# A change to a kernel

A Trainium2 kernel in Tile. Each change is traced through the code before it is run; then its result is given, and at the end why.

## The inputs

From the reference program:

~~~python
D_MODEL = 1024
BATCH = 1
SEQ = 128
DEPTH = 2
DEC_BATCH = 1
DEC_SEQ = 512
PAST_LEN = 256
GRID_W = 64
EPS = 1e-6
N_EVEN = (DEPTH + 1) // 2
N_ODD = DEPTH // 2
SSD_HEADS = 16
SSD_HEAD_DIM = 64
D_SSD = SSD_HEADS * SSD_HEAD_DIM
SSD_GROUPS = 2
SSD_STATE = 64
SSD_CONV_W = 4
SSD_CHUNK = 128
SSD_CONV_CH = D_SSD + 2 * SSD_GROUPS * SSD_STATE
ATT_HEADS = 8
ATT_HALF_DIM = 64
ATT_V_DIM = 2 * ATT_HALF_DIM
D_ATT = ATT_HEADS * ATT_V_DIM
Q_BLOCK = 128
ROPE_THETA = 10000.0
AXIS_ROT_DIM = ATT_HALF_DIM // 2
D_RNN = 1024
RNN_BLOCKS = 16
RNN_BLOCK_W = D_RNN // RNN_BLOCKS
RNN_CONV_W = 4
RG_C = 8.0
D_FF = 2816
FFN_CONV_W = 3
D_IN_EVEN = D_SSD + SSD_CONV_CH + 2 * SSD_HEADS + 3 * D_ATT
D_IN_ODD = 2 * D_RNN
kernel_name = 'hybrid_ssd_diffattn_rglru_dit_step'
~~~

The reference program's inputs, by name, type and shape:

~~~text
x_prompt: float32 [1, 128, 1024]
x_sample: float32 [1, 512, 1024]
c: float32 [1, 1024]
cache_attn_k: float32 [1, 1, 256, 8, 2, 64]
cache_attn_v: float32 [1, 1, 256, 8, 128]
state_ssd_fwd: float32 [1, 1, 16, 64, 64]
state_ssd_bwd: float32 [1, 1, 16, 64, 64]
state_lru_fwd: float32 [1, 1, 1024]
state_lru_bwd: float32 [1, 1, 1024]
c_ctx: float32 [1024]
w_mod: float32 [2, 1024, 6144]
b_mod: float32 [2, 6144]
norm_mix_g: float32 [2, 1024]
norm_ffn_g: float32 [2, 1024]
ssd_attn_w_in: float32 [1, 1024, 5408]
ssd_conv_w: float32 [1, 4, 1280]
ssd_conv_b: float32 [1, 1280]
ssd_a_log: float32 [1, 2, 16]
ssd_dt_bias: float32 [1, 2, 16]
ssd_d: float32 [1, 16]
ssd_norm_g: float32 [1, 1024]
diff_lambda: float32 [1, 4, 64]
diff_norm_g: float32 [1, 128]
ssd_attn_w_out: float32 [1, 2048, 1024]
lru_w_in: float32 [1, 1024, 2048]
lru_conv_w: float32 [1, 4, 1024]
lru_conv_b: float32 [1, 1024]
lru_wa: float32 [1, 2, 16, 64, 64]
lru_ba: float32 [1, 2, 1024]
lru_wx: float32 [1, 2, 16, 64, 64]
lru_bx: float32 [1, 2, 1024]
lru_lambda: float32 [1, 2, 1024]
lru_w_out: float32 [1, 1024, 1024]
ffn_w_up: float32 [2, 1024, 5632]
ffn_conv_w: float32 [2, 3, 5632]
ffn_conv_b: float32 [2, 5632]
ffn_w_down: float32 [2, 2816, 1024]
final_norm_g: float32 [1024]
~~~

## The kernel

This version passes the check below. Parts that the changes do not touch are left out, as marked.

~~~python
import heapq
import math
from contextlib import ExitStack
import concourse.bass as bass
import concourse.tile as tile
from concourse import mybir
from concourse._compat import with_exitstack
F32 = mybir.dt.float32
F32R = mybir.dt.float32r
AF = mybir.ActivationFunctionType
OP = mybir.AluOpType
AX = mybir.AxisListType.X
D = 1024
KD = D // 128
NP = 128
NS = 512
# ... lines 17 to 23 stand in the diff
NF = D_FF // 128
HEADS = 8
PAST = 256
SWAP16 = list(range(16, 32)) + list(range(16))
# ... lines 28 to 33 stand in the diff
SSD = (28, 6, 5, 4, 4, 3, 3, 5, 3, 7, 2, 2, 4, 3)
class Core:
    pass
class Weights:
    def __init__(self, nc, pool, items):
        self.nc, self.pool, self.items = nc, pool, items
# ... lines 40 to 46 left out
            t = self.pool.tile([128, 8, 128], F32, name="wraw", tag="wraw", bufs=self.n_raw)[:, :kt, :w]
# ... lines 48 to 50 left out
    def ahead(self):
        self.pump()
        while self.parted < len(self.items) and self.parted < self.next + self.n_part:
            ap, kt, w = self.items[self.parted]
            raw = self.raw.pop(self.parted)
            hi = self.pool.tile([128, 8, 128], F32R, name="whi", tag="whi", bufs=self.n_part)[:, :kt, :w]
            lo = self.pool.tile([128, 8, 128], F32R, name="wlo", tag="wlo", bufs=self.n_part)[:, :kt, :w]
            self.nc.scalar.copy(hi, raw)
            self.nc.gpsimd.tensor_sub(lo, raw, hi.bitcast(F32))
            self.parts[self.parted] = (hi, lo)
            self.parted += 1
            self.pump()
    def get(self):
        if self.next >= self.parted:
            self.ahead()
        p = self.parts.pop(self.next)
        self.next += 1
        return p
class Mods:
    def __init__(self, nc, pool, todo):
# ... lines 71 to 73 left out
        self.n_first, self.first = 0, None
        self.late = None
        self.limit = len(todo)
    def pump(self):
        while self.loaded < self.limit:
            first = self.loaded < self.n_first
            if self.loaded >= (self.next + 16 if first else max(self.next, self.n_first) + 2):
# ... lines 81 to 83 left out
            pool, n = (self.first, 16) if first else (self.pool, 2)
# ... lines 85 to 92 left out
    def step(self):
        self.flush()
        if self.next < len(self.todo):
            self.todo[self.next][1](self.raw.pop(self.next))
            self.next += 1
            self.pump()
@with_exitstack
def tile_hybrid_step(ctx: ExitStack, tc: tile.TileContext, a, o):
# ... lines 101 to 105 left out
    const = ctx.enter_context(tc.tile_pool(name="const", bufs=1))
    keep = ctx.enter_context(tc.tile_pool(name="keep", bufs=1))
    wpool = ctx.enter_context(tc.tile_pool(name="weights", bufs=1))
    dpool = ctx.enter_context(tc.tile_pool(name="scratch", bufs=1, space=bass.MemoryType.DRAM))
    ident = const.tile([128, 128], F32, name="ident")
    tri = const.tile([128, 2, 128], F32, name="tri")
    ones = const.tile([128, 128], F32, name="ones")
    zeros = const.tile([128, 32], F32, name="zeros")
    expo = const.tile([128, 8], F32, name="expo")
    X = keep.tile([128, KD, NT], F32, name="X")
    hhi = [keep.tile([128, NT], F32R, name=f"hhi{i}") for i in range(KD)]
    hlo = [keep.tile([128, NT], F32R, name=f"hlo{i}") for i in range(KD)]
    k.sq = keep.tile([128, NT], F32, name="sq")
    PAR = []
    def rows(name, ap, n):
        PAR.append((name, ap, n))
# ... lines 122 to 149 left out
    def par(name, i=0, n=1):
        return PC[:, pcol[name] + i:pcol[name] + i + n]
# ... lines 152 to 157 left out
    modc = [const.tile([128, 2, 48], F32, name=f"modc{l}") for l in range(2)]
    acol = [[const.tile([128, 2, KD], F32, name=f"acol{l}{w}") for w in range(2)] for l in range(2)]
    scp = const.tile([128, KD, 32], F32, name="scp")
    acc_pool = ctx.enter_context(tc.tile_pool(name="acc", bufs=1))
    def fma(out, in0, scalar, in1, op0=OP.mult, op1=OP.add, **kw):
        nc.vector.scalar_tensor_tensor(out, in0, scalar, in1, op0=op0, op1=op1, **kw)
    def make_mod(l, part, kt, half=None):
        j0, nj = (0, 4) if half is None else (2 * half, 2)
        np_ = 32 * nj
        def run(raw):
            if half is None:
                m = small()
            elif kt == 0:
                m = k.mps = mtile("m" if part else "o")
            else:
                m = k.mps
            for j in range(nj):
                nc.tensor.matmul(m[32 * j:32 * j + 32, :256], scp[:, kt, :], raw[:, j * 256:(j + 1) * 256],
                                 start=half is None or kt == 0, stop=half is None or kt == KD - 1)
            if half is not None and kt < KD - 1:
                return
            if half is not None or kt == 0:
                k.macc = acc_pool.tile([128, 256], F32, name="macc", tag="macc", bufs=2)
# ... lines 181 to 183 left out
            if kt == KD - 1:
                M.late = lambda acc=k.macc: finish(acc)
        def finish(acc):
            t2 = small()
            for t in range(2):
                nc.tensor.transpose(t2[:, np_ * t:np_ * t + np_], acc[:np_, 128 * t:128 * t + 128], ident[:np_, :np_])
            tv = t2[:, :2 * np_].rearrange("p (t j r) -> p j t r", t=2, j=nj)
            i0, n = 8 * part + 2 * j0, 2 * nj
            bv = par(f"b_mod{l}", i0, n).rearrange("p (j t) -> p j t", t=2)
            for s in range(2):
                nc.vector.tensor_add(modc[l][:, s, i0:i0 + n].rearrange("p (j t) -> p j t", t=2),
                                     tv[:, :, :, 1 - s], bv)
            if part in (1, 4):
                g = par(("g_mix" if part == 1 else "g_ffn") + str(l), 2 * j0, n)
                for s in range(2):
                    fma(acol[l][part // 4][:, s, 2 * j0:2 * j0 + n], modc[l][:, s, i0:i0 + n], 1.0, g,
                        op0=OP.add, op1=OP.mult)
        return run
    items = []
    def add_w(ap, r0, kt, c0, w=128):
        items.append((ap[r0:r0 + 128 * kt, c0:c0 + w], kt, w))
    def map_rows(l, part, kt, c0, w):
        return a["w_mod"][l, kt * 128:(kt + 1) * 128, part * 1024 + c0:part * 1024 + c0 + w]
    todo = [(map_rows(0, part, kt, 512 * half, 512), make_mod(0, part, kt, half))
            for half in range(2) for part in (1, 0) for kt in range(KD)]
    n_first = len(todo)
    todo += [(map_rows(l, part, kt, 0, 1024), make_mod(l, part, kt))
             for l in range(2) for part in range(6) if l or part > 1 for kt in range(KD)]
    mctx = ExitStack()
    M = Mods(nc, mctx.enter_context(tc.tile_pool(name="maps", bufs=1, side="right")), todo)
    M.n_first = n_first
    w_in = a["ssd_attn_w_in"][0]
    w_out = a["ssd_attn_w_out"][0]
    add_w(w_in, 0, 8, 2048)
    add_w(w_in, 0, 8, 2176)
    add_w(w_in, 0, 8, 2304, 32)
    plan = [("x", 0), ("x", 4), ("x", 1), ("x", 5), ("z", 0), ("z", 4), ("x", 2), ("x", 6), ("z", 1), ("z", 5),
            ("x", 3), ("x", 7), ("z", 2), ("z", 6), ("z", 3), ("z", 7)]
    for what, t in plan:
        add_w(w_in, 0, 8, (1024 if what == "x" else 0) + 128 * t)
# ... lines 224 to 232 stand in the diff
        up, dn = a["ffn_w_up"][l], a["ffn_w_down"][l]
        base = 0
        starts = []
        for n in FF_CHUNKS:
            starts.append(base)
            base += n
        def ups(c, j0, j1):
            for j in range(starts[c] + j0, starts[c] + j1):
                add_w(up, 0, 8, 128 * j)
                add_w(up, 0, 8, D_FF + 128 * j)
        def downs(c):
            for n in range(8):
                add_w(dn, 128 * starts[c], FF_CHUNKS[c], 128 * n)
        for c, n in enumerate(FF_CHUNKS):
            ups(c, 0, early(c))
# ... lines 248 to 262 stand in the diff
    def after(n, f):
        heapq.heappush(k.events, (k.clock + n, k.count, f))
        k.count += 1
    def tick(n=1):
        k.clock += n
        while k.events and k.events[0][0] <= k.clock:
            heapq.heappop(k.events)[2]()
        for e in list(k.bg):
            e[1] -= n
            while e[1] <= 0:
                try:
                    e[1] += next(e[0])
                except StopIteration:
                    k.bg.remove(e)
                    break
    def spawn(gen):
        e = [gen, 0]
        k.bg.append(e)
        return e
    def until(cond):
        while not cond():
            assert k.bg or k.events
            tick(1)
    def drain(*es):
        until(lambda: not any(e in k.bg for e in es))
    def mm3(ps, w, x, c0, c1, p0, start, stop):
        (whi, wlo), (xhi, xlo) = w, x
        nc.tensor.matmul(ps[:whi.shape[-1], p0:p0 + c1 - c0], whi, xhi[:, c0:c1], start=start, stop=False)
        nc.tensor.matmul(ps[:whi.shape[-1], p0:p0 + c1 - c0], whi, xlo[:, c0:c1], start=False, stop=False)
        nc.tensor.matmul(ps[:whi.shape[-1], p0:p0 + c1 - c0], wlo, xhi[:, c0:c1], start=False, stop=stop)
    def wk(w, kt):
        return w[0][:, kt], w[1][:, kt]
    def wide():
        return k.psum.tile([128, 1024], F32, name="wide", tag=k.wide_tag, bufs=k.wide_bufs)
    def gemm(xs, n=1, n_k=None):
        n_k = n_k or len(xs)
        W.ahead()
        ws, ps = [], []
        for _ in range(n):
            ws.append(W.get())
            ps.append(wide())
        for kt, x in enumerate(xs):
            for w, p in zip(ws, ps):
                for c0, c1 in HALVES:
                    mm3(p, wk(w, kt), x, c0, c1, OFF + c0, kt == 0, kt == n_k - 1)
                tick(2)
        W.limit = len(items)
        M.step()
# ... lines 311 to 316 stand in the diff
        (lo_eng or nc.vector).tensor_sub(lo[:, n0:n1], src, hi[:, n0:n1].bitcast(F32))
    def conv(pool, ps, cw, cb, ntaps, t, nt, tag, bufs):
        out = pool.tile([128, NT], F32, name=tag, tag=tag, bufs=bufs)
        conv_into(out, ps, cw, cb, ntaps, t, nt)
        return out
    def conv_into(out, ps, cw, cb, ntaps, t, nt):
        left = ntaps // 2
        nc.scalar.activation(out, ps, AF.Identity, scale=par(cw, left * nt + t), bias=par(cb, t))
        for j in range(ntaps):
            s = j - left
            if s < 0:
# ... lines 328 to 340 stand in the diff
            k.m_tags.append(tag)
# ... lines 342 to 398 stand in the diff
        k.m_tags = ["m", "o"]
        k.narrow = narrow
        k.wide_tag, k.wide_bufs = ("s", 2) if narrow else ("g", 3)
    sctx = ExitStack()
    def small_loads():
        pool = sctx.enter_context(tc.tile_pool(name="state", bufs=1, side="right"))
# ... lines 405 to 416 left out
        for d, nm in enumerate(("state_ssd_fwd", "state_ssd_bwd")):
# ... lines 418 to 420 left out
            ends.append(t)
# ... lines 422 to 425 left out
    def mix_factors(lp):
        lv = const.tile([128, 2], F32, name="lv")
        for i in range(2):
            fma(lp[:, 2 * i], lp[:, 2 * i], 1.0, lp[:, 2 * i + 1], op0=OP.mult, op1=OP.mult, accum_out=lv[:, i:i + 1])
# ... lines 430 to 432 left out
        nc.vector.tensor_scalar(k.nlam, k.nlam, -lam_init, None, op0=OP.add)
        k.subg = const.tile([128, 1], F32, name="subg")
        nc.vector.tensor_scalar(k.subg, par("diff_g"), 1.0 - lam_init, None, op0=OP.mult)
    xd = dpool.tile([128, KD, NT], F32, name="xd")
    def start():
        with ExitStack() as st:
            pool = st.enter_context(tc.tile_pool(name="p0", bufs=1))
            M.first = pool
            crow = pool.tile([16, 128], F32, name="crow")
            nc.sync.dma_start(ident, a["k_const"][:, 0:128])
            nc.sync.dma_start(crow[0:8], vec(a["c"][0]))
            nc.sync.dma_start(crow[8:16], vec(a["c_ctx"]))
            xt = pool.tile([128, 5, D], F32, name="xt")
# ... lines 446 to 450 left out
            at = 0
# ... lines 452 to 488 left out
            rs = pool.tile([128, 5], F32, name="rs")
            def unit_rows(c):
                c0, c1 = CHUNKS[c]
                m = k.psum.tile([128, 512], F32, name="rr", tag="g", bufs=2)
# ... lines 493 to 512 left out
            def scaled(kt):
                t = pool.tile([128, NT], F32, name="xs", tag="xs", bufs=2)
                nc.vector.memset(t[:, NP:S0], 0.0)
                for s, cols in STREAMS:
                    A, B = acol[0][0][:, s, kt:kt + 1], modc[0][:, s, kt:kt + 1]
                    nc.scalar.activation(hhi[kt][:, cols], xn[:, kt, cols], AF.Identity, scale=A, bias=B)
                    nc.vector.tensor_scalar(t[:, cols], xn[:, kt, cols], A, B, op0=OP.mult, op1=OP.add)
                (nc.gpsimd if kt in (5, 7) else nc.vector).tensor_sub(hlo[kt], t, hhi[kt].bitcast(F32))
            def blocks():
                for half in range(2):
                    while M.next < 16 + 16 * half:
                        M.step()
                    M.flush()
                    for kt in range(4 * half, 4 * half + 4):
                        scaled(kt)
                    if half == 0:
# ... lines 529 to 531 left out
                    for kt in range(4 * half, 4 * half + 4):
                        for _ in range(3 * (half == 0)):
                            M.step()
                        yield H[kt]
            out = gemm(blocks(), 2, KD)
            for b in range(1, nblk):
                params(b)
            nc.scalar.dma_start(xd, X)
            return out
    def softplus(pool, out, x, sign, n):
# ... lines 542 to 544 left out
        nc.scalar.activation(e, ax, AF.Exp, scale=-1.0)
        nc.vector.tensor_scalar(ax, e, 2.0, None, op0=OP.add)
# ... lines 547 to 549 left out
        nc.vector.tensor_scalar(p, ax, 1.0 / 15, None, op0=OP.mult)
        for c in (13, 11, 9, 7, 5, 3):
            fma(p, p, 1.0 / c, ax, op0=OP.add, op1=OP.mult)
        fma(p, p, 1.0, z, op0=OP.add, op1=OP.mult)
        nc.vector.tensor_scalar(e, x, float(sign), 0.0, op0=OP.mult, op1=OP.max)
        fma(out, p, 2.0, e, op0=OP.mult, op1=OP.add)
    def half_unit(xs, evac, maps=True):
        W.ahead()
        w = W.get()
        for c0, c1 in HALVES:
            ps = k.psum.tile([128, 512], F32, name="gh", tag="g", bufs=2)
            for kt, x in enumerate(xs):
                mm3(ps, wk(w, kt), x, c0, c1, 0, kt == 0, kt == len(xs) - 1)
                tick(1)
            evac(ps[:, :c1 - c0], c0, c1)
        if maps:
# ... lines 566 to 576 stand in the diff
        dtb, nega, dcol, ends, lp = k.given
        nc.scalar.activation(nega, nega, AF.Exp)
        nc.vector.tensor_scalar(nega, nega, -1.0, None, op0=OP.mult)
        BT = conv(pool, ps[0], "ssd_cw", "ssd_cb", 4, 8, 10, "E", 4)
        CT = conv(pool, ps[1], "ssd_cw", "ssd_cb", 4, 9, 10, "CT", 1)
        nc.scalar.activation(BT, BT, AF.Silu)
        nc.scalar.activation(CT, CT, AF.Silu)
        dtT = pool.tile([32, NT], F32, name="dtT", tag="dtT")
        def dt_out(p, c0, c1):
            nc.scalar.copy(dtT[:, c0:c1], p[:32])
        half_unit(H, dt_out)
# ... lines 588 to 600 left out
        def prep():
            m = mtile()
            for c, (c0, c1) in enumerate(CHUNKS):
                nc.tensor.transpose(m[:, 32 * c:32 * c + 32], dtT[:, c0:c1], ident[:32, :32])
            x = k.ldt = pool.tile([128, 160], F32, name="dA")
            nc.vector.tensor_add(x.rearrange("p (c h) -> p c h", c=5), m[:, :160].rearrange("p (c h) -> p c h", c=5),
                                 dtb[:, None, :].to_broadcast([128, 5, 32]))
            softplus(pool, dt, x, 1, 160)
            nc.vector.tensor_mul(x.rearrange("p (c h) -> p c h", c=5), dt.rearrange("p (c h) -> p c h", c=5),
                                 nega[:, None, :].to_broadcast([128, 5, 32]))
            yield SSD[0]
            m, m2 = mtile(), mtile()
# ... lines 613 to 616 left out
            nc.tensor.matmul(m2[:, :160], ones, x, start=True, stop=True)
            nc.scalar.copy(acs, m[:, :160])
# ... lines 619 to 628 left out
            m, m2 = mtile(), mtile()
# ... lines 630 to 650 left out
        def heads(t, d, n, part, c0, nt):
            src = ad[16 * d + 2 * t:16 * d + 2 * t + 2, c0:]
            nc.sync.dma_start(part, bass.AP(tensor=src.tensor, offset=src.offset, ap=[[0, n], [640, 2], [1, nt]]))
        def mask_terms():
# ... lines 655 to 666 left out
            for i, t in enumerate(order):
# ... lines 668 to 685 left out
                if i % 2 == 0:
                    while k.y_done < i:
                        yield 1
                    cs = []
# ... lines 690 to 699 left out
                mm = Ms[t] = pool.tile([128, 2, 640], F32, name="M", tag="M", bufs=2)
                nc.gpsimd.tensor_add(mm, es[0], es[1])
                yield SSD[8]
        def y_terms():
            for i in range(4):
                ts = (i, 4 + i)
# ... lines 706 to 709 left out
                for d in range(2):
# ... lines 711 to 717 left out
                    cs = (0, 1, 2, 3) if d == 0 else (0, 4, 3, 2)
# ... lines 719 to 740 left out
                for g, t in enumerate(ts):
# ... lines 742 to 745 left out
                    M_, x, cs = Ms.pop(t), xtk[t], Cs[t]
# ... lines 747 to 800 left out
        drain(*jobs)
# ... lines 802 to 806 left out
    def attention(ctx2, OT):
        pool = k.tmp = ctx2.enter_context(tc.tile_pool(name="att", bufs=1))
        k.n_sqt = 2
# ... lines 810 to 848 left out
                def out(p, c0, c1):
                    if c0 == 0:
                        nc.scalar.copy(fp, p[:, :NP])
                        nc.scalar.copy(f[:, :c1 - S0], p[:, S0:c1])
                    else:
                        nc.scalar.copy(f[:, c0 - S0:], p)
# ... lines 855 to 884 left out
            r = pool.tile([128, 2], F32, name="rs", tag="rs", bufs=2)
# ... lines 886 to 934 left out
        def grab(src, n):
            w = 128 * n
            sq = pool.tile([128, 512], F32, name="osq", tag="sw", bufs=2)
            on = pool.tile([128, 512], F32, name="on", tag="on", bufs=1)
            nc.scalar.copy(on[:, :w], src)
            nc.scalar.activation(sq[:, :w], on[:, :w], AF.Square)
            return on, sq
        def normalize(on, sq, n):
            w = 128 * n
            v = pool.tile([128, 4], F32, name="ov", tag="ov", bufs=2)
            nc.vector.reduce_sum(v[:, :n], sq[:, :w].rearrange("p (j e) -> p j e", j=n), axis=AX)
            nc.vector.tensor_scalar(v[:, :n], v[:, :n], 1.0 / 128, EPS, op0=OP.mult, op1=OP.add)
            nc.gpsimd.tensor_tensor(v[:, :n], v[:, :n], expo[:, :n], op=OP.pow)
            ov = on[:, :w].rearrange("p (j e) -> p j e", j=n)
            nc.vector.tensor_mul(ov, ov, v[:, :n, None].to_broadcast([128, n, 128]))
        def place(on, n, dst):
            m = mtile()
            for j in range(n):
                nc.tensor.transpose(m[:, 128 * j:128 * j + 128], on[:, 128 * j:128 * j + 128], ident)
            nc.scalar.activation(dst, m[:, :128 * n], AF.Copy, scale=subg)
        sts = []
        k.scored = k.valued = 0
        def attend():
            us = [[h, j] for h in range(HEADS) for j in range(5)]
            todo = {}
            for i in range(len(us) + 4):
# ... lines 961 to 966 left out
                if i in todo:
                    place(*todo.pop(i))
                done = None
                if 2 <= i < len(us) + 2:
# ... lines 971 to 974 left out
                    if u[1] >= 3:
                        n = 4 if u[1] == 3 else 1
                        dst = OT[:, u[0], S0:] if n == 4 else OT[:, u[0], :NP]
# ... lines 978 to 982 left out
                        k.scored = us[i][0] + 1
                    yield 1 if short else ATT[7]
                if done:
                    normalize(*done, n)
                    todo[i + 1] = (done[0], n, dst)
                if 1 <= i < len(us) + 1:
# ... lines 989 to 1018 stand in the diff
        ps = start()
        with ExitStack() as c2:
            ssd(c2, ps)
        evp = ev.enter_context(tc.tile_pool(name="ev", bufs=1))
        OT = evp.tile([128, KD, NT], F32, name="OT")
        with ExitStack() as c2:
            attention(c2, OT)
    def ffn(l, final=None):
# ... lines 1027 to 1033 stand in the diff
                if not gate:
                    vals[j] = c
                    return
                nc.scalar.activation(c, c, AF.Silu)
                nc.vector.tensor_mul(c, c, vals.pop(j))
                hi = pool.tile([128, NT], F32R, name="hidh", tag="hidh", bufs=9)
                lo = pool.tile([128, NT], F32R, name="hidl", tag="hidl", bufs=9)
                split_into((hi, lo), c)
                hid[j] = (hi, lo)
            ups = [(j, g) for c, n in enumerate(FF_CHUNKS) for j in range(ffn_starts[c], ffn_starts[c] + n)
# ... lines 1044 to 1061 stand in the diff
                up(1)
# ... lines 1063 to 1074 stand in the diff
            pool = k.tmp = st.enter_context(tc.tile_pool(name="lru", bufs=1))
            k.n_sqt, k.sq_tag = 4, "t0"
            bd = [pool.tile([128, 2, 2, 128], F32, name=f"bd{i}") for i in range(2)]
            for b in bd:
                nc.gpsimd.memset(b, 0.0)
            cols = pool.tile([128, 6, 2, 8], F32, name="lcols")
            cb = [cols[:, i].rearrange("p d t -> p (d t)") for i in range(6)]
            hba, hbx, s2, s4 = range(4)
            nc.vector.tensor_scalar(cb[hba], par("lru_ba", 0, 16), 0.5, None, op0=OP.mult)
            nc.vector.tensor_scalar(cb[hbx], par("lru_bx", 0, 16), 0.5, None, op0=OP.mult)
            softplus(pool, cb[4], par("lru_lam", 0, 16), -1, 16)
            nc.vector.tensor_scalar(cb[s2], cb[4], -2.0, None, op0=OP.mult)
            nc.vector.tensor_scalar(cb[s4], cb[4], -4.0, None, op0=OP.mult)
            last = pool.tile([128, 2, 8], F32, name="last")
            def col(i, d, t):
                return cols[:, i, d, t:t + 1]
            def gates_in(t):
                b = bd[t % 2]
                for i, nm in enumerate(("lru_wa", "lru_wx")):
# ... lines 1094 to 1096 left out
            def tmp(tag, bufs=1):
                return pool.tile([128, NT], F32, name=tag, tag=tag, bufs=bufs)
            gys = {}
            def recur(t, ps):
                xr = conv(pool, ps, "lru_cw", "lru_cb", 4, t, 8, "xr", 3)
                v = Core()
                def parts():
                    v.xp = (pool.tile([128, NT], F32R, name="xh", tag="xh", bufs=2),
                            pool.tile([128, NT], F32R, name="xl", tag="xl", bufs=2))
                    split_into(v.xp, xr)
                def blocks():
# ... lines 1108 to 1110 left out
                    nc.scalar.copy(v.bh, b)
# ... lines 1112 to 1115 left out
                def product(d, i):
                    if i == 0:
                        hs.append([])
                    w = tmp("t%d" % i, 4)
                    hs[d].append(w)
                    for c0, c1 in HALVES:
                        ps = mtile()
                        mm3(ps, (v.bh[:, d, i], v.bl[:, d, i]), v.xp, c0, c1, 0, True, True)
                        nc.scalar.activation(w[:, c0:c1], ps[:, :c1 - c0], AF.Tanh, scale=0.5,
                                             bias=col(hba if i == 0 else hbx, d, t))
                def decay(d):
                    t1 = hs[d][0]
                    inv, e = tmp("inv", 2), tmp("e", 4)
                    nc.scalar.activation(inv, t1, AF.Exp, scale=col(s4, d, t), bias=col(s4, d, t))
                    nc.scalar.activation(t1, t1, AF.Tanh, scale=col(s2, d, t), bias=col(s2, d, t))
                    hs[d] += [inv, e]
                def forms(d):
                    t1, t2, inv, e = hs[d]
                    fma(t2, t2, 1.0, xr, op0=OP.add, op1=OP.mult)
                    nc.vector.tensor_scalar(inv, inv, 0.5, 0.5, op0=OP.mult, op1=OP.add)
                    fma(e, t1, 1.0, inv, op0=OP.subtract, op1=OP.mult)
                    fma(inv, e, 2.0, inv, op0=OP.add, op1=OP.mult)
                    nc.gpsimd.tensor_mul(t2, t2, inv)
                    fma(e, t1, 1.0, inv, op0=OP.add, op1=OP.mult)
                def roots():
                    for t1, t2, inv, e in hs:
                        nc.scalar.activation(t1, t1, AF.Sqrt, scale=-1.0)
                    for t1, t2, inv, e in hs:
                        nc.gpsimd.tensor_mul(t2, t2, t1)
                        nc.gpsimd.memset(e[:, NP:S0], 0.0)
                        nc.gpsimd.memset(t2[:, NP:S0], 0.0)
                def scan(d):
                    t1, t2, inv, e = hs[d]
                    if d == 0:
                        nc.vector.tensor_copy(t2[:, S0 - 1:S0], par("h0", t))
                        nc.vector.tensor_tensor_scan(t1, e, t2, 0.0, op0=OP.mult, op1=OP.add)
                        nc.vector.tensor_copy(last[:, 0, t:t + 1], t1[:, NP - 1:NP])
                        return
                    nc.vector.tensor_tensor_scan(t1[:, ::-1], e[:, ::-1], t2[:, ::-1], par("h1", t),
                                                 op0=OP.mult, op1=OP.add)
                    nc.vector.tensor_copy(last[:, 1, t:t + 1], t1[:, 0:1])
                    nc.gpsimd.tensor_add(hs[0][0], hs[0][0], t1)
                def gated():
                    fma(gys[t], hs[0][0], 0.5, gys[t], op0=OP.mult, op1=OP.mult)
                    k.scanned = t + 1
                after(1, blocks)
                after(LRU[0], parts)
                for d in range(2):
                    at = LRU[0] + LRU[1 + d]
                    after(at, lambda d=d: product(d, 0))
                    after(at + 1, lambda d=d: product(d, 1))
                    after(at + 2, lambda d=d: decay(d))
                    at += 2 + LRU[3 + d]
                    after(at, lambda d=d: forms(d))
                after(at + LRU[5], roots)
                after(at + LRU[5] + LRU[6], lambda: scan(0))
                after(at + LRU[5] + LRU[6], lambda: scan(1))
                after(at + LRU[5] + LRU[6] + LRU[7], gated)
            def gelu(t, ps):
                g = gys[t] = tmp("gy", 8)
                nc.scalar.activation(g, ps, AF.Square)
                c = math.sqrt(2 / math.pi)
                nc.vector.tensor_scalar(g, g, c * 0.044715, c, op0=OP.mult, op1=OP.add)
                nc.vector.tensor_mul(g, g, ps)
                after(5, lambda: nc.scalar.activation(g, g, AF.Tanh))
# ... lines 1181 to 1188 stand in the diff
                recur(t, gemm(H, 1)[0])
                gelu(t, gemm(H, 1)[0])
            until(lambda: k.scanned > 6)
            for t in range(7):
# ... lines 1193 to 1204 stand in the diff
            nc.vector.tensor_copy(lt, m[:16, :128])
            for d, nm in enumerate(("new_lru_fwd", "new_lru_bwd")):
                nc.scalar.dma_start(o[nm][0, 0].rearrange("(t c) -> t c", c=128), lt[8 * d:8 * d + 8])
            k.n_sqt, k.sq_tag = 3, "sqt"
    ffn(0)
    while M.next < len(todo):
        M.step()
    M.flush()
    mctx.close()
    odd()
    with ExitStack() as fin:
# ... lines 1216 to 1238 stand in the diff
        "ssd_attn_w_in", "ssd_conv_w", "ssd_conv_b", "ssd_a_log", "ssd_dt_bias", "ssd_d", "ssd_norm_g",
        "diff_lambda", "diff_norm_g", "ssd_attn_w_out", "lru_w_in", "lru_conv_w", "lru_conv_b", "lru_wa",
        "lru_ba", "lru_wx", "lru_bx", "lru_lambda", "lru_w_out", "ffn_w_up", "ffn_conv_w", "ffn_conv_b",
        "ffn_w_down", "final_norm_g"]
_OUTS = [("y_prompt", (1, 128, 1024)), ("y_sample", (1, 512, 1024)), ("new_attn_k", (1, 1, 128, 8, 2, 64)),
         ("new_attn_v", (1, 1, 128, 8, 128)), ("new_ssd_fwd", (1, 1, 16, 64, 64)),
# ... lines 1245 to 1259 left out
def kernel(**inputs):
# ... lines 1261 to 1277 left out
    return tuple(r.results[0][f"out_{name}_dram"] for name, _ in _OUTS)
~~~

## The check

Each version is built for the chip and then run in the instruction-level simulator with its race detector on. The run must end, and the outputs must be finite and agree with the reference within bounds. A version can fail by a data race, a semaphore race, a deadlock, NaN or inf, wrong values, a read of memory that it has not written, or a refusal by the build. The simulator fills memory that was never written with NaN and refuses most reads of bytes that still belong to an earlier tile. Tile gives a tile its slot at its first write; tiles of one tag take their slots in the order in which the code first writes them, while other ready work may be reordered; a deadlock over slots is found when the kernel is built. The race detector takes semaphore waits and drains, with what follows from them, as order. Queue order serves between TensorE's matmuls and transposes, except in the row-tile case below; on another engine it does not order a compute instruction's write after an earlier compute instruction's read, whatever the distance. It also counts as data races, when nothing orders them, two engines on one PSUM bank and 32-partition quadrant, reads included; two matmuls from different row tiles of one tiling mode into one bank and quadrant; and two Pool instructions in which different Q7 cores both read or both write the same 16 partitions, the cores being counted from each operand's start partition. A wait on an engine's compute instruction covers its earlier compute instructions. Most reads of SBUF or PSUM bytes last written under another tensor's name are refused, padding included.

## Change 1, to the kernel above

~~~diff
--- before.py
+++ after.py
@@ -17,7 +17,7 @@
 GAP = 2
 S0 = NP + GAP
 NT = S0 + NS
-HALF = 322
+HALF = 386
 OFF = 512 - HALF
 EPS = 1e-6
 D_FF = 2816
@@ -28,6 +28,9 @@
 CHUNKS = [(0, NP)] + [(S0 + 128 * i, S0 + 128 * (i + 1)) for i in range(NS // 128)]
 STREAMS = ((0, slice(0, NP)), (1, slice(S0, NT)))
 HALVES = ((0, HALF), (HALF, NT))
+HALF_CHUNKS = ((0, 1, 2), (3, 4))
+SEGS = (((0, 0, NP), (1, S0, HALF)), ((1, HALF, NT),))
+NORM = (5, 4, 4, 1)
 FF_CHUNKS = (5, 5, 4, 4, 4)
 LRU = (9, 9, 27, 3, 10, 7, 8, 6)
 ATT = (3, 2, 6, 5, 3, 3, 2, 3, 2)
@@ -224,9 +227,10 @@
     for h in range(HEADS):
         for b in (2336, 3360, 4384):
             add_w(w_in, 0, 8, b + 128 * h)
-    for half in range(2):
-        for n in range(8):
-            add_w(w_out, 1024 * half, 8, 128 * n)
+    for part in range(2):
+        for hf in range(2):
+            for n in range(8):
+                add_w(w_out, 1024 * part, 8, 128 * n)
     def early(c):
         return FF_CHUNKS[c] - 1 if 0 < c < len(FF_CHUNKS) - 1 else FF_CHUNKS[c]
     def ffn_items(l):
@@ -248,15 +252,17 @@
             if c:
                 downs(c - 1)
             ups(c, early(c), n)
-        downs(len(FF_CHUNKS) - 1)
+        for hf in range(2):
+            downs(len(FF_CHUNKS) - 1)
         return starts
     ffn_starts = ffn_items(0)
     lw_in, lw_out = a["lru_w_in"][0], a["lru_w_out"][0]
     for t in range(8):
         add_w(lw_in, 0, 8, 1024 + 128 * t)
         add_w(lw_in, 0, 8, 128 * t)
-    for n in range(8):
-        add_w(lw_out, 0, 8, 128 * n)
+    for hf in range(2):
+        for n in range(8):
+            add_w(lw_out, 0, 8, 128 * n)
     ffn_items(1)
     W = Weights(nc, wpool, items)
     k.bg, k.events, k.clock, k.count = [], [], 0, 0
@@ -311,6 +317,35 @@
         W.ahead()
         return [p[:, OFF:OFF + NT] for p in ps]
     H = list(zip(hhi, hlo))
+    def gemm_first(n):
+        W.ahead()
+        ws, ps = [], []
+        for _ in range(n):
+            ws.append(W.get())
+            ps.append(wide())
+        for hf, (c0, c1) in enumerate(HALVES):
+            until(lambda: k.ready[hf])
+            for kt, x in enumerate(H):
+                for w, p in zip(ws, ps):
+                    mm3(p, wk(w, kt), x, c0, c1, OFF + c0, kt == 0, kt == KD - 1)
+                    tick(1)
+        M.step()
+        W.ahead()
+        return [p[:, OFF:OFF + NT] for p in ps]
+    def block_half(xs, hf, evac, ns=(0,)):
+        W.ahead()
+        c0, c1 = HALVES[hf]
+        ws, ps = [], []
+        for _ in ns:
+            ws.append(W.get())
+            ps.append(k.psum.tile([128, 512], F32, name="gh", tag="g", bufs=2) if k.narrow else wide())
+        for kt, x in enumerate(xs):
+            for w, p in zip(ws, ps):
+                mm3(p, wk(w, kt), x, c0, c1, 0, kt == 0, kt == len(xs) - 1)
+                tick(1)
+        for n, p in zip(ns, ps):
+            evac(n, p)
+        W.ahead()
     def split_into(pair, src, n0=0, n1=NT, lo_eng=None):
         hi, lo = pair
         nc.scalar.copy(hi[:, n0:n1], src)
@@ -328,13 +363,14 @@
                 fma(out[:, -s:], ps[:, :NT + s], par(cw, j * nt + t), out[:, -s:])
             elif s > 0:
                 fma(out[:, :NT - s], ps[:, s:], par(cw, j * nt + t), out[:, :NT - s])
-    def square_acc(src, first):
-        if first:
-            nc.scalar.activation(k.sq, src, AF.Square)
+    def square_acc(n, c0=0, c1=NT):
+        src = X[:, n, c0:c1]
+        if n == 0:
+            nc.scalar.activation(k.sq[:, c0:c1], src, AF.Square)
         else:
-            t = k.tmp.tile([128, NT], F32, name="sqt", tag=k.sq_tag, bufs=k.n_sqt)
+            t = k.tmp.tile([128, NT], F32, name="sqt", tag=k.sq_tag, bufs=k.n_sqt)[:, c0:c1]
             nc.scalar.activation(t, src, AF.Square)
-            nc.vector.tensor_add(k.sq, k.sq, t)
+            nc.vector.tensor_add(k.sq[:, c0:c1], k.sq[:, c0:c1], t)
     def mtile(tag=None):
         if tag is None:
             tag = k.m_tags.pop(0)
@@ -342,57 +378,76 @@
         return k.psum.tile([128, 512], F32, name="mt", tag=tag, bufs=1)
     def small():
         return mtile("m" if k.narrow else None)
-    def rstd_cols():
+    def rstd_cols(hf):
         m = mtile()
-        for c, (c0, c1) in enumerate(CHUNKS):
-            nc.tensor.matmul(m[:, 16 * c:16 * c + 16], k.sq[:, c0:c1], ones[:, :16], start=True, stop=True)
-        v = acc_pool.tile([128, 5], F32, name="msq", tag="msq", bufs=2)
-        nc.vector.tensor_scalar(v, m[:, 0:80:16], 1.0 / D, EPS, op0=OP.mult, op1=OP.add)
-        r = acc_pool.tile([128, 5], F32, name="rstd", tag="rstd", bufs=2)
-        nc.gpsimd.tensor_tensor(r, v, expo[:, :5], op=OP.pow)
+        n = len(HALF_CHUNKS[hf])
+        for i, c in enumerate(HALF_CHUNKS[hf]):
+            c0, c1 = CHUNKS[c]
+            nc.tensor.matmul(m[:, 16 * i:16 * i + 16], k.sq[:, c0:c1], ones[:, :16], start=True, stop=True)
+        v = acc_pool.tile([128, 3], F32, name="msq", tag="msq", bufs=2)
+        nc.vector.tensor_scalar(v[:, :n], m[:, 0:16 * n:16], 1.0 / D, EPS, op0=OP.mult, op1=OP.add)
+        r = acc_pool.tile([128, 3], F32, name="rstd", tag="rstd", bufs=2)
+        nc.gpsimd.tensor_tensor(r[:, :n], v[:, :n], expo[:, :n], op=OP.pow)
         return r
-    def rstd_rows():
-        r = rstd_cols()
-        if k.wide_tag == "s":
-            w = wide()
-            rs, rp = w[:, 512:], w[:, :512]
-        else:
-            rs, rp = mtile(), mtile()
-        for c in range(5):
-            out = rp[:, :128] if c == 0 else rs[:, 128 * (c - 1):128 * c]
-            nc.tensor.matmul(out, r[:, c:c + 1].to_broadcast([128, 128]), ident, start=True, stop=True)
-        return rp[:, :128], rs
-    def normed(src, A, B):
-        rr = rstd_rows()
-        ts = {}
+    def rstd_rows(hf, r):
+        m = mtile()
+        h0 = HALVES[hf][0]
+        for i, c in enumerate(HALF_CHUNKS[hf]):
+            q = CHUNKS[c][0] - h0
+            nc.tensor.matmul(m[:, q:q + 128], r[:, i:i + 1].to_broadcast([128, 128]), ident, start=True, stop=True)
+        rr = k.tmp.tile([128, HALF], F32, name="rr", tag="rr", bufs=1)
+        for _, c0, c1 in SEGS[hf]:
+            nc.scalar.copy(rr[:, c0 - h0:c1 - h0], m[:, c0 - h0:c1 - h0])
+        return rr
+    k.ready = [True, True]
+    def norm_later(hf, A, B, first=None):
+        h0, h1 = HALVES[hf]
+        box, ts = Core(), {}
+        k.ready[hf] = False
+        def cols():
+            box.r = rstd_cols(hf)
+        def rows():
+            box.rr = rstd_rows(hf, box.r)
         def low(kt):
             t = ts.pop(kt)
             if kt % 2 or not B:
-                (nc.gpsimd if kt % 2 else nc.vector).tensor_sub(hlo[kt], t, hhi[kt].bitcast(F32))
+                (nc.gpsimd if kt % 2 else nc.vector).tensor_sub(hlo[kt][:, h0:h1], t[:, h0:h1],
+                                                                hhi[kt][:, h0:h1].bitcast(F32))
                 return
-            for s, cols in STREAMS:
-                fma(hlo[kt][:, cols], t[:, cols], B(s, kt), hhi[kt][:, cols].bitcast(F32), op0=OP.add, op1=OP.subtract)
-        for kt in range(KD):
-            t = ts[kt] = k.tmp.tile([128, NT], F32, name="sqt", tag=k.sq_tag, bufs=k.n_sqt)
-            if kt % 2 or not B:
-                nc.gpsimd.memset(t[:, NP:S0], 0.0)
-            for s, cols in STREAMS:
-                fma(t[:, cols], rr[s], A(s, kt), src[:, kt, cols], op0=OP.mult, op1=OP.mult)
-                if B and kt % 2:
-                    nc.scalar.activation(t[:, cols], t[:, cols], AF.Identity, bias=B(s, kt))
-                elif B:
-                    nc.scalar.activation(hhi[kt][:, cols], t[:, cols], AF.Identity, bias=B(s, kt))
-            if kt % 2 or not B:
-                nc.scalar.copy(hhi[kt], t)
+            for s, c0, c1 in SEGS[hf]:
+                fma(hlo[kt][:, c0:c1], t[:, c0:c1], B(s, kt), hhi[kt][:, c0:c1].bitcast(F32),
+                    op0=OP.add, op1=OP.subtract)
+        def scale(kt):
+            if kt < KD:
+                t = ts[kt] = k.tmp.tile([128, NT], F32, name="sqt", tag=k.sq_tag, bufs=k.n_sqt)
+                whole = kt % 2 or not B
+                if whole and hf == 0:
+                    nc.gpsimd.memset(t[:, NP:S0], 0.0)
+                for s, c0, c1 in SEGS[hf]:
+                    fma(t[:, c0:c1], box.rr[:, c0 - h0:c1 - h0], A(s, kt), X[:, kt, c0:c1], op0=OP.mult, op1=OP.mult)
+                    if B and whole:
+                        nc.scalar.activation(t[:, c0:c1], t[:, c0:c1], AF.Identity, bias=B(s, kt))
+                    elif B:
+                        nc.scalar.activation(hhi[kt][:, c0:c1], t[:, c0:c1], AF.Identity, bias=B(s, kt))
+                if whole:
+                    nc.scalar.copy(hhi[kt][:, h0:h1], t[:, h0:h1])
             if kt:
                 low(kt - 1)
-        low(KD - 1)
-    def modulated(l, which):
-        normed(X, lambda s, kt: acol[l][which][:, s, kt:kt + 1],
-               lambda s, kt: modc[l][:, s, 24 * which + kt:24 * which + kt + 1])
-    def add_gated(ps, n, l, part):
-        for s, cols in STREAMS:
-            fma(X[:, n, cols], ps[:, cols], modc[l][:, s, 8 * part + n:8 * part + n + 1], X[:, n, cols])
+            k.ready[hf] = kt == KD
+        at = NORM[0] if first is None else first
+        after(at, cols)
+        at += NORM[1]
+        after(at, rows)
+        at += NORM[2]
+        for kt in range(KD + 1):
+            after(at + NORM[3] * kt, lambda kt=kt: scale(kt))
+    def modulated(hf, l, which):
+        norm_later(hf, lambda s, kt: acol[l][which][:, s, kt:kt + 1],
+                   lambda s, kt: modc[l][:, s, 24 * which + kt:24 * which + kt + 1])
+    def add_gated(p, hf, n, l, part):
+        h0 = HALVES[hf][0]
+        for s, c0, c1 in SEGS[hf]:
+            fma(X[:, n, c0:c1], p[:, c0 - h0:c1 - h0], modc[l][:, s, 8 * part + n:8 * part + n + 1], X[:, n, c0:c1])
     k.n_sqt, k.sq_tag = 3, "sqt"
     def psum_plan(pool, narrow):
         k.psum = pool
@@ -566,11 +621,6 @@
             M.step()
         W.ahead()
     lam_init = 0.8 - 0.6 * math.exp(0.0)
-    def to_tokens(T, src, t):
-        g = wide()
-        for c, (c0, c1) in enumerate(CHUNKS):
-            nc.tensor.transpose(g[:, 128 * c:128 * c + 128], src[:, c0:c1], ident)
-        nc.scalar.copy(T[:, :, 128 * t:128 * t + 128], g[:, :640].rearrange("p (c f) -> p c f", c=5))
     def ssd(ctx2, ps):
         pool = k.tmp = ctx2.enter_context(tc.tile_pool(name="ssd", bufs=1))
         order = [0, 4, 1, 5, 2, 6, 3, 7]
@@ -989,30 +1039,43 @@
                     flip(us[i - 1])
                     yield 1 if short else ATT[8]
         for t in range(KD):
-            after(5 * t + 8, lambda t=t: square_acc(X[:, t], t == 0))
+            after(5 * t + 8, lambda t=t: square_acc(t))
         e = spawn(attend())
         for h in range(HEADS):
             project(h)
         until(lambda: not k.events)
-        normed(X, lambda s, kt: par("ssd_g", kt), None)
-        nc.gpsimd.dma_start(X, xd)
-        def residual(n, last):
-            def out(p, c0, c1):
-                for s, cols in STREAMS:
-                    b0, b1 = max(c0, cols.start), min(c1, cols.stop)
-                    if b0 < b1:
-                        fma(X[:, n, b0:b1], p[:, b0 - c0:b1 - c0], modc[0][:, s, 16 + n:17 + n], X[:, n, b0:b1])
-            half_unit(H, out)
-            if last:
-                square_acc(X[:, n], n == 0)
-        for n in range(8):
-            residual(n, False)
-        drain(e)
-        for kt in range(KD):
-            for s, cols in STREAMS:
-                split_into(H[kt], OT[:, kt, cols], cols.start, cols.stop)
-        for n in range(8):
-            residual(n, True)
+        def restored(hf):
+            c0, c1 = HALVES[hf]
+            until(lambda: k.ready[hf])
+            nc.gpsimd.dma_start(X[:, :, c0:c1], xd[:, :, c0:c1])
+        norm_later(0, lambda s, kt: par("ssd_g", kt), None, 0)
+        restored(0)
+        norm_later(1, lambda s, kt: par("ssd_g", kt), None)
+        def join(kt, hf):
+            for _, c0, c1 in SEGS[hf]:
+                split_into(H[kt], OT[:, kt, c0:c1], c0, c1)
+        for top in (True, False):
+            for hf in range(2):
+                if top and hf:
+                    restored(hf)
+                elif not top and hf == 0:
+                    until(lambda: not k.events)
+                for n in range(8):
+                    def evac(n, p):
+                        add_gated(p, hf, n, 0, 2)
+                        if not top:
+                            square_acc(n, *HALVES[hf])
+                    block_half(H, hf, evac, (n,))
+                    if top and n % 2:
+                        M.step()
+                if top and hf == 0:
+                    drain(e)
+                if top:
+                    for kt in range(KD):
+                        after(2 * kt, lambda kt=kt, hf=hf: join(kt, hf))
+                else:
+                    until(lambda: not k.events)
+                    modulated(hf, 0, 1)
         k.n_sqt = 3
     with ExitStack() as ev:
         psum_plan(ev.enter_context(tc.tile_pool(name="ps1", bufs=1, space=PSUM)), True)
@@ -1027,7 +1090,6 @@
         with ExitStack() as st:
             psum_plan(st.enter_context(tc.tile_pool(name=f"psf{l}", bufs=1, space=PSUM)), False)
             pool = k.tmp = st.enter_context(tc.tile_pool(name=f"ffn{l}", bufs=1))
-            modulated(l, 1)
             hid, vals = {}, {}
             def up_out(j, gate, ps):
                 c = conv(pool, ps, f"ffn_cw{l}", f"ffn_cb{l}", 3, j + NF * gate, 2 * NF, "gc" if gate else "vc", 2)
@@ -1044,18 +1106,16 @@
                    for g in range(2)]
             def up(n):
                 js = [ups.pop(0) for _ in range(n)]
-                for (j, g), ps in zip(js, gemm(H, n)):
+                for (j, g), ps in zip(js, gemm(H) if n == 1 else gemm_first(n)):
                     up_out(j, g, ps)
-            def down(c, last):
-                xs = [hid.pop(j) for j in range(ffn_starts[c], ffn_starts[c] + FF_CHUNKS[c])]
+            def hidden(c):
+                return [hid.pop(j) for j in range(ffn_starts[c], ffn_starts[c] + FF_CHUNKS[c])]
+            def down(c):
+                xs = hidden(c)
                 for n in range(8):
-                    ps = gemm(xs, 1)[0]
-                    for s, cols in STREAMS:
-                        fma(X[:, n, cols], ps[:, cols], modc[l][:, s, 40 + n:41 + n], X[:, n, cols])
-                    if last:
-                        square_acc(X[:, n], n == 0)
-                        if final:
-                            final(n)
+                    p = gemm(xs)[0]
+                    for hf, (c0, c1) in enumerate(HALVES):
+                        add_gated(p[:, c0:c1], hf, n, l, 5)
             nch = len(FF_CHUNKS)
             up(3)
             for _ in range(2 * FF_CHUNKS[0] - 3):
@@ -1063,12 +1123,23 @@
             for c in range(1, nch):
                 for _ in range(2 * early(c)):
                     up(1)
-                down(c - 1, False)
+                down(c - 1)
                 for _ in range(2 * (FF_CHUNKS[c] - early(c))):
                     up(1)
-            down(nch - 1, True)
-            if final:
-                final(None)
+            xs = hidden(nch - 1)
+            for hf in range(2):
+                def evac(n, p):
+                    add_gated(p, hf, n, l, 5)
+                    square_acc(n, *HALVES[hf])
+                    if final:
+                        final(n, hf)
+                for n in range(8):
+                    block_half(xs, hf, evac, (n,))
+                until(lambda: not k.events)
+                if final:
+                    final(None, hf)
+                else:
+                    modulated(hf, 1, 0)
     def odd():
         with ExitStack() as st:
             psum_plan(st.enter_context(tc.tile_pool(name="psl", bufs=1, space=PSUM)), False)
@@ -1181,8 +1252,7 @@
                 after(7, lambda: fma(g, g, 1.0, ps, op0=OP.add, op1=OP.mult))
             gates_in(0)
             gates_in(1)
-            modulated(1, 0)
-            p0, p1 = gemm(H, 2)
+            p0, p1 = gemm_first(2)
             recur(0, p0)
             gelu(0, p1)
             for t in range(1, 8):
@@ -1193,12 +1263,14 @@
                 split_into(H[t], gys[t])
             until(lambda: not k.events)
             split_into(H[7], gys[7])
-            n = 0
-            for m in (3, 1, 1, 1, 1, 1):
-                for ps in gemm(H, m):
-                    add_gated(ps, n, 1, 2)
-                    square_acc(X[:, n], n == 0)
-                    n += 1
+            for hf in range(2):
+                def evac(n, p):
+                    add_gated(p, hf, n, 1, 2)
+                    square_acc(n, *HALVES[hf])
+                for ns in ((0, 1, 2), (3,), (4,), (5,), (6,), (7,)) if hf == 0 else [(n,) for n in range(8)]:
+                    block_half(H, hf, evac, ns)
+                until(lambda: not k.events)
+                modulated(hf, 1, 1)
             m = mtile()
             nc.tensor.transpose(m[:16, :128], last.rearrange("p d t -> p (d t)"), ident)
             lt = pool.tile([16, 128], F32, name="lt")
@@ -1216,23 +1288,34 @@
         fp = fin.enter_context(tc.tile_pool(name="fin", bufs=1, side="right"))
         yt = fp.tile([128, 5, D], F32, name="yt")
         wait = []
-        def final(n):
+        def to_tokens(src, n, hf):
+            g = wide()
+            cs = HALF_CHUNKS[hf]
+            for i, c in enumerate(cs):
+                nc.tensor.transpose(g[:, 128 * i:128 * i + 128], src[:, CHUNKS[c][0]:CHUNKS[c][1]], ident)
+            nc.scalar.copy(yt[:, cs[0]:cs[-1] + 1, 128 * n:128 * n + 128],
+                           g[:, :128 * len(cs)].rearrange("p (c f) -> p c f", c=len(cs)))
+        def outputs(hf, r):
+            for i, c in enumerate(HALF_CHUNKS[hf]):
+                v = yt[:, c]
+                if c % 2:
+                    nc.scalar.activation(v, v, AF.Copy, scale=r[:, i:i + 1])
+                else:
+                    nc.vector.tensor_scalar(v, v, r[:, i:i + 1], None, op0=OP.mult)
+                dst = o["y_prompt"][0] if c == 0 else o["y_sample"][0, 128 * (c - 1):128 * c]
+                nc.sync.dma_start(dst, v)
+        def final(n, hf):
             if wait:
-                to_tokens(yt, wait[0][1], wait.pop(0)[0])
-            if n is None:
-                r = rstd_cols()
-                for c in range(5):
-                    v = yt[:, c]
-                    if c % 2:
-                        nc.scalar.activation(v, v, AF.Copy, scale=r[:, c:c + 1])
-                    else:
-                        nc.vector.tensor_scalar(v, v, r[:, c:c + 1], None, op0=OP.mult)
-                    dst = o["y_prompt"][0] if c == 0 else o["y_sample"][0, 128 * (c - 1):128 * c]
-                    nc.sync.dma_start(dst, v)
+                to_tokens(*wait.pop(0))
+            if n is not None:
+                c0, c1 = HALVES[hf]
+                xg = k.tmp.tile([128, NT], F32, name="xg", tag=k.sq_tag, bufs=k.n_sqt)
+                nc.scalar.activation(xg[:, c0:c1], X[:, n, c0:c1], AF.Copy, scale=par("g_fin", n))
+                wait.append((xg, n, hf))
                 return
-            xg = k.tmp.tile([128, NT], F32, name="xg", tag=k.sq_tag, bufs=k.n_sqt)
-            nc.scalar.activation(xg, X[:, n], AF.Copy, scale=par("g_fin", n))
-            wait.append((n, xg))
+            after(NORM[0], lambda: after(NORM[1], lambda r=rstd_cols(hf): outputs(hf, r)))
+            if hf:
+                until(lambda: not k.events)
         ffn(1, final)
 _INS = ["x_prompt", "x_sample", "c", "cache_attn_k", "cache_attn_v", "state_ssd_fwd", "state_ssd_bwd",
         "state_lru_fwd", "state_lru_bwd", "c_ctx", "w_mod", "b_mod", "norm_mix_g", "norm_ffn_g",
~~~

### Trace

1. The hunks, in order.
 - HALF becomes 386, so OFF = 126 and HALVES = (0,386),(386,642).
 - HALF_CHUNKS, SEGS and NORM are new tables.
 - `w_out`, the last `downs` and `lw_out` are queued once per half.
 - `gemm_first` and `block_half` are new; they use `wide()` or tag "g".
 - `square_acc`, `rstd_cols` and `rstd_rows` take column ranges. Tag "rr" is new in `k.tmp`; msq and rstd shrink to 3 columns.
 - `norm_later` turns `normed` into events and sets `k.ready`.
 - `add_gated` takes a half tile. The old `to_tokens` goes.
 - The attention tail becomes two parts by two halves, with split DMAs of `X` from `xd`.
 - `ffn`, `odd` and the final output run per half.

2. Geometry. CHUNKS are (0,128),(130,258),(258,386),(386,514),(514,642), so 386 is a chunk boundary. `gemm` writes wide columns 126..512 and 512..768: one bank per half, with no matmul across the 512-column edge. `block_half` writes from column 0, 386 or 256 columns, within one bank. Old users of HALVES: `product` and `half_unit` use 512-column tiles; the attention `out` copies `p[:, S0:c1]` to `f[:, :256]` and then `f[:, 256:]` from 256 columns, 512 in all. All fit.

3. Weight order. The attention loop is top/hf/n, 32 gets, against part/hf/n items with kt = 8. The odd loop takes 3+1+1+1+1+1, then 8 singles: 16 items. The last chunk takes 8+8 items with kt = 4, and `xs = hidden(nch - 1)` has 4 entries. Three weights held at once also occurred in the old `gemm(H, 3)`. The streams agree.

4. `rstd_rows`. For hf 0, q = 0, 130, 258; columns 128 and 129 of `m` stay unwritten. Are they read? The copies follow SEGS, 0:128 and 130:386, so no. For hf 1, q = 0 and 128, copied as 0:256. `box.rr[:, c0 - h0:c1 - h0]` uses the same segments. Operands: PSUM is read by ScalarE and VectorE only; the Pool `pow` works on SBUF `r`, `v`, `expo`. That is legal under the Trainium skill's PSUM page.

5. Gap columns 128:130 of H. With B and even kt, `scale` does not write them. Who did? The `ssd_g` norm has B None, so `whole` holds, the memset covers `t[:, NP:S0]`, and `hhi` and `hlo` are written over 0:386, giving zeros. `join` skips the gap. In `odd`, `split_into(H[t], gys[t])` writes it: `gys` there is the gelu of a zero product times a finite scan, so zero. For hf 1 the memset is skipped, and reads of `t` are 386:642, all written by the fma. Closed.

6. Norm timing. Events fall at 5 (cols), 9 (rows), 13..21 (scale 0..8). `scale(8)` only runs `low(7)` and sets ready. In the attention tail, hf 0 is scheduled after its blocks; hf 1 gives 64 ticks, so it ends inside the attention pool. Hf 1 is scheduled at the end of `attention`, and no tick follows before `ffn` has set `k.psum` and `k.tmp`. Does it touch a closed pool? `k.tmp.tile` is evaluated when the event runs, and no tile exists yet, so no. In `gemm_first(3)` half 0 gives 24 ticks, then `until(lambda: k.ready[hf])`. In `odd`, `gemm_first(2)` gives 16 and `until` supplies the rest. From `odd` to `ffn(1)` it is alike.

7. Are the matmuls emitted before H is written? In `gemm_first`, hf 0 reads 0:386, finished earlier, while events write 386:642; hf 1 waits for ready. Later `gemm(H)` calls come after both. In the tail, `restored(hf)` waits for ready before the DMA and the blocks. Joins for hf 0 are queued after its top blocks and after `drain(e)`; `until(lambda: not k.events)` precedes the second part. Closed.

8. X and `k.sq`. `restored(0)` overwrites X columns 0:386 after all eight hf 0 scales read them. Norm 1 reads 386:642, and `restored(1)` waits for it. `k.sq` is rewritten per half only when `not top`, after both old statistics were taken. `rstd_cols(0)` at tick 5 of the hf 1 blocks reads 0:386, while `square_acc` writes 386:642. The DMA waits are Tile's, from tracked accesses.

9. Slots of "sqt", two in attention. At tick 16 `square_acc(1)` falls between scale(3) and scale(4). The first writes are ts[2], ts[3], sq, ts[4]; `low(3)` is emitted after ts[4]. Does ts[4] need a slot that `low(3)` must free? The sq tile is freed by its own add, which needs nothing from ts[4]. Even if the slot of ts[3] were chosen, `low(3)` runs on Pool, where `scale(4)` puts nothing, and needs nothing from ts[4], so it can go ahead. No cycle. "rr" has one buffer; its second write comes after the last hf 0 scale. No cycle.

10. PSUM tags. Wide plan: g 3×2 banks plus m and o, 8 banks. Narrow: s 2×2, g 2, m, o, 8 banks. `gemm_first(3)` and the (0,1,2) block fill g; events use m and o. Each event's mtile is consumed by its own instructions. The two halves' accumulation groups lie in different banks, so `start` in one does not clear the other.

11. Mods. Attention now calls `M.step` 8 times instead of 16. `modulated(0, 0, 1)` needs layer 0 parts 3 and 4: next = 56 plus a flush, 57 steps. `start` reaches 32 and its `gemm` 33. Printed: `half_unit(H, dt_out)` gives 34. The plan's sixteen x and z units, eight heads of three units and the tail's 8 add up to 82 if all step; with either the 16 or the 24 not stepping, 66 or 58. The callers are left out, but these cases reach 57. `modulated(hf, 1, 0)` needs 80 plus a flush; `ffn(0)` adds one `gemm_first`, 41 ups and 32 downs, 74 steps, so that closes.

12. Final. `wait` carries (xg, n, hf); `final(None, hf)` pops the eighth. `yt[:, 0:3]` or `[:, 3:5]` is filled from 384 or 256 transposed columns of one bank, sources inside the written half. The nested `after` evaluates `rstd_cols(hf)` five ticks on, and `outputs` runs four ticks later; hf 1 ends with `until`. Chunk rows of the halves are disjoint, so hf 0 stores do not meet hf 1 writes.

13. Space and names. "rr" adds a tile of 1544 bytes per partition in the attention, ffn and lru pools; the totals cannot be formed from the printed lines. The old `to_tokens` has no caller in the printed lines apart from the rewritten `final`. Late-bound `hf` in the evac closures is used at once; `join` binds it as a default.

14. Weighing. No fault was found. The riskiest new access is the deferred hf 1 norm that writes H while matmuls of hf 0 run; `until(lambda: k.ready[hf])` and disjoint columns close it. What remains open is SBUF space for "rr" and the unseen step count. The forecast is a pass.

Verdict before the run: it passes the check (chance of passing: 76 in 100).

### Result

The version passed the check.

## Why change 1 passed

A near version deadlocked:

~~~text
DeadlockException: Deadlock detected!
Tile wraw_6502 (needed by I-6503, InstDMACopy from kernel.py::51) is waiting for a slot of tag 'wraw' (without tag= or offset=, a tile's tag is its name) of pool 'weights' (bufs=3); all of that tag's slots are held by wraw_5888, wraw_6037, wraw_6195.
Tile rr_6283 (needed by I-6284, InstTensorCopy from kernel.py::400) is waiting for a slot of tag 'rr' (without tag= or offset=, a tile's tag is its name) of pool 'att' (bufs=1); all of that tag's slots are held by rr_6277.
Tile wide_6341 (needed by I-6342, InstMatmult from kernel.py::952) is waiting for a slot of tag 's' of pool 'ps1' (bufs=2); all of that tag's slots are held by wide_6285, wide_6314.
[cut]
~~~

From that version to this one:

~~~diff
--- before.py
+++ after.py
@@ -1045,8 +1045,11 @@
             project(h)
         until(lambda: not k.events)
-        for hf in range(2):
-            norm_later(hf, lambda s, kt: par("ssd_g", kt), None, 0)
-        until(lambda: all(k.ready))
-        nc.gpsimd.dma_start(X, xd)
+        def restored(hf):
+            c0, c1 = HALVES[hf]
+            until(lambda: k.ready[hf])
+            nc.gpsimd.dma_start(X[:, :, c0:c1], xd[:, :, c0:c1])
+        norm_later(0, lambda s, kt: par("ssd_g", kt), None, 0)
+        restored(0)
+        norm_later(1, lambda s, kt: par("ssd_g", kt), None)
         def join(kt, hf):
             for _, c0, c1 in SEGS[hf]:
@@ -1054,5 +1057,7 @@
         for top in (True, False):
             for hf in range(2):
-                if not top and hf == 0:
+                if top and hf:
+                    restored(hf)
+                elif not top and hf == 0:
                     until(lambda: not k.events)
                 for n in range(8):
~~~

The riskiest place is the attention tail, where tag "rr" has `bufs=1` and both halves need one. In this version `norm_later(0, ...)` is followed by `restored(0)`, whose `until(lambda: k.ready[hf])` returns only once `scale(8)` has run. Every half-0 read of its `rr` is therefore written in the code before half 1 is scheduled, so that slot can be released.

The near version called `norm_later` for both halves with `first` 0. Both event sets then fall on the same ticks: rows 0, rows 1, then `scale(0)` of half 0, `scale(0)` of half 1, `scale(1)` of half 0. The message shows `rr_6283` waiting for the slot held by `rr_6277`. That slot is freed only after half 0's later scales. Half 1's first "sqt" tile is first written by the `fma` that reads the new `rr`, while half 0's next "sqt" tile comes after it in tag order. That closes the cycle; the "sqt" link is likely, as the message is cut and does not print it. The waits on `wraw` and `s` are likely consequences.

A likely link, from the account of Tile under "The check", is the rule that tiles of one tag are first written in code order. `restored(1)`, before half 1's blocks, keeps the second DMA behind half 1's reads of `X`.

On a chip. No chip run of this version is shown, and a pass in the simulator leaves that open.

The trace in hindsight. Step 9 decided it: "its second write comes after the last hf 0 scale" is what `restored(0)` enforces, and the near run shows the cost of losing it. Steps 7 and 8 give the matching order for `H` and `X`. Recounted: scales at ticks 13 to 21, 32 gets against 32 `w_out` items, 1544 bytes for "rr", 74 steps in `ffn(0)`. Steps 11 and 13 rested partly on left-out lines; the pass settles that the space fits and that the modulation columns arrive in time. Step 9 did not name the interleaving of two norms as the alternative that fails.

To carry over. When a normalisation is split into deferred halves sharing a one-buffer tag, check that every read of the first half's tile is issued before the second half's first write, and that other shared tags do not put the second half's tiles ahead of those reads.
